# A change to a kernel

A Trainium2 kernel in raw Bass. Each change is traced through the code before it is run; then its result is given, and at the end why.

## The inputs

From the reference program:

~~~python
D_MODEL = 1024
BATCH = 1
SEQ = 256
DEPTH = 2
CTX_LEN = 256
GRID_W = 64
POOL_GROUPS = 4
POOL_WINDOWS = (2, 4, 8, 16)
POOL_GROUP_DIM = 64
POOL_WIDTH = POOL_GROUPS * POOL_GROUP_DIM
NA_HEADS = 4
NA_HEAD_DIM = 64
NA_WIDTH = NA_HEADS * NA_HEAD_DIM
NA_WIN_ROWS = 8
NA_WIN_COLS = 16
NA_QCOLS = 16
NA_KCOLS = NA_QCOLS + NA_WIN_COLS
SGU_GROUPS = 4
SGU_GROUP_DIM = 64
SGU_WIDTH = SGU_GROUPS * SGU_GROUP_DIM
SGU_CHUNK = 128
MLA_HEADS = 4
MLA_Q_RANK = 256
MLA_KV_RANK = 128
MLA_NOPE_DIM = 64
MLA_ROPE_DIM = 32
MLA_V_DIM = 64
MLA_WIDTH = MLA_HEADS * MLA_V_DIM
MLA_SCALE = (MLA_NOPE_DIM + MLA_ROPE_DIM) ** -0.5
ROPE_BASE = 10000.0
ATTN_Q_BLOCK = 128
MIX_WIDTH = POOL_WIDTH + NA_WIDTH + SGU_WIDTH + MLA_WIDTH
IN_A = POOL_WIDTH
IN_B = 3 * NA_WIDTH
IN_C = 2 * SGU_WIDTH
IN_D = MLA_Q_RANK + MLA_KV_RANK + MLA_ROPE_DIM
OFF_B = IN_A
OFF_C = OFF_B + IN_B
OFF_D = OFF_C + IN_C
IN_WIDTH = OFF_D + IN_D
N_EXPERTS = 16
N_EXPERT_GROUPS = 4
TOP_K = 2
D_EXPERT = 256
~~~

The reference program's inputs, by name, type and shape:

~~~text
x: float32 [1, 256, 1024]
c: float32 [1, 1024]
ctx: float32 [1, 256, 1024]
c_ctx: float32 [1024]
ada_w: float32 [2, 1024, 6144]
ada_b: float32 [2, 6144]
norm1_g: float32 [2, 1024]
norm2_g: float32 [2, 1024]
w_in: float32 [2, 1024, 1952]
w_out: float32 [2, 1024, 1024]
pool_w: float32 [2, 4, 64, 64]
pool_s: float32 [2, 256]
na_rpb: float32 [2, 4, 15, 31]
sgu_norm_g: float32 [2, 256]
sgu_w: float32 [2, 4, 128, 128]
sgu_b: float32 [2, 4, 128]
mla_q_norm_g: float32 [2, 256]
mla_w_uq: float32 [2, 256, 384]
mla_kv_norm_g: float32 [2, 128]
mla_w_ukv: float32 [2, 128, 512]
router_w: float32 [1024, 16]
router_b: float32 [16]
moe_w_gate: float32 [2, 16, 1024, 256]
moe_w_up: float32 [2, 16, 1024, 256]
moe_w_down: float32 [2, 16, 256, 1024]
final_g: float32 [1024]
~~~

## The kernel

This version passes the check below. Parts that the changes do not touch are left out, as marked.

~~~python
from contextlib import ExitStack
import numpy as np
import concourse.bass as bass
from concourse import mybir
F32 = mybir.dt.float32
F32R = mybir.dt.float32r
ALU = mybir.AluOpType
ACT = mybir.ActivationFunctionType
AX = mybir.AxisListType
P = 128
D = 1024
KC = D // P
S = 256
T = 2 * S
DEPTH = 2
# ... lines 16 to 32 left out
BW = 256
# ... lines 34 to 41 left out
C_ID, C_ONE, C_EPS, C_COS, C_SIN, C_FLIP, C_NEGM, C_INV, C_RANK = np.cumsum(
# ... lines 43 to 93 left out
def build(nc, a, out):
    with ExitStack() as ctx:
# ... lines 96 to 175 left out
        N = Region(area_at, area_size)
# ... lines 177 to 180 left out
        nh = N.sb("nh", [P, 2, T])
        I = Region(area_at + 4096, area_size - 4096)
# ... lines 183 to 215 left out
        mod_row = nc.alloc_sbuf_tensor_at("mod_row", [P, 2, BW], F32, offset=sgu_w_at)
        gap_row = nc.alloc_sbuf_tensor_at("gap_row", [P, 2, BW], F32, offset=area_at + 16384)
        norm_row = nc.alloc_sbuf_tensor_at("norm_row", [P, 2, BW], F32, offset=h_at + 4 * KC * T + 8 * D)
# ... lines 219 to 222 left out
        h_tok = [nc.alloc_sbuf_tensor_at(f"h_tok{i}", [P, 4, D], F32R, offset=h_at + 4 * KC * T * i) for i in range(2)]
# ... lines 224 to 241 left out
        ident = const[:, C_ID:C_ID + P]
        ones = const[:, C_ONE:C_ONE + P]
        eps = const[:, C_EPS:C_EPS + 1]
        bank = [ctx.enter_context(nc.psum_tensor(f"bank{i}", [P, 512], F32)) for i in range(8)]
# ... lines 246 to 256 left out
        ada_mm, m_row, m_turn, s_mod = sem("ada_mm"), sem("m_row"), sem("m_turn"), sem("s_mod")
# ... lines 258 to 276 left out
        s_const2, s_sel, s_pos, s_more, q_tok, q_ta, q_td = (sem(n) for n in (
            "s_const2", "s_sel", "s_pos", "s_more", "q_tok", "q_ta", "q_td"))
# ... lines 279 to 304 left out
            if RAW <= n < RAW + EARLY:
                return first_in[n - RAW], 16
            return loaded[n % RAW], 16 * (n // RAW + (n < RAW or n % RAW >= EARLY))
        def wide(block):
            return block[:, :, :].rearrange("p (k g) n -> p k (g n)", k=2)
        def quad(q):
            return [(q // QUADS, 4 * (q % QUADS) + g) for g in range(4)]
        W_COLS = [6, 7, 5, 4, 0, 1, 2, 3]
        W_SLOT = [0, 1, 2, 0, 1, 0, 1, 0]
# ... lines 314 to 320 stand in the diff
        ORDER = []
        for l in range(DEPTH):
            w_in_blocks = [(l, N_ADA + b) for b in range(N_WIN)]
            w_out_blocks = [(l, N_ADA + N_WIN + b) for b in range(N_WOUT)]
            order = quad(0) + quad(1) if l == 0 else []
            for n in range(N_WIN):
                order = order + [w_in_blocks[n]]
                if l == 1 and n == 1:
                    order = order + quad(IN_GAP[0]) + quad(IN_GAP[1])
# ... lines 330 to 338 stand in the diff
            return blocks_before(l) + l * SPLIT_PER_LAYER + r - N_ADA
        def raw_index(l, r):
            for n in range(DEPTH):
                before = blocks_before(n) + n * N_MOE + sum(len(o) for o in ORDER[:n])
                if (l, r) in ORDER[n]:
                    return before + ORDER[n].index((l, r))
            assert r == N_ADA + N_WIN + N_WOUT
            return blocks_before(l) + l * N_MOE + sum(len(o) for o in ORDER[:l + 1])
        def block_cols(r):
# ... lines 348 to 356 left out
                jobs += [("mla", pair, t) for pair in range(HEADS // 2) for t in (2, 3)]
            return jobs
        SMALL = 11
        SUM_BANK = [6, 3, 7, 3, 7]
        def roots_before(i):
            return i + (3 if i > 2 else 0)
        def units_before(l):
            return sum(len(combine_units(n)) for n in range(l))
        X_BANK = [4, 5, 6, 7, 1, 2, 4, 5]
# ... lines 366 to 372 stand in the diff
        SUM_STEPS = 2
        def strips(l, c):
            return [2 * s + c % 2 for s in range(2)] if streams(l) == 2 else [c % 4]
        JOBS = 16
        MIX_ORDER = [0, 1, 2, 3, 6, 4, 5, 7]
        MIX_BANK = {0: 0, 1: 1, 4: 7, 5: 2}
        MIX_PLACE = {0: 1, 1: 2, 4: 3, 5: 4}
        def mixed_by(l, c):
            kind, pair = ("na", c - 2) if c < 4 else ("mla", c - 6)
# ... lines 382 to 411 left out
        def dealt(tokens, nt, k):
            return tokens[:, 0:nt, :].rearrange("p t (r c f) -> p t r c f", r=2, c=4)[:, :, k // 4, :, k % 4 * 32:(k % 4 + 1) * 32]
        def turned(src, width):
            return src[:, 0:width].rearrange("p (t f c) -> p t c f", c=4, f=32)
        def gate_up(block, c):
            return block[:, :, :].rearrange("p (r c) n -> p r c n", r=2)[:, :, c, :]
        def order(role, e):
            return nth(role, e // 2, e % 2)
        def rounds(eng, l, one_round, skip, finish=None, rest=None):
            first = []
            def read_first():
                eng.wait_ge(s_more, l + 1)
                first.append(eng.value_load(more[0:1, 0:1], min_val=0, max_val=1))
# ... lines 425 to 474 left out
        def _(sp):
            def free_slot(l, p):
                if p >= (RAW if l else 8):
                    bl, br = ORDER[l][p - RAW]
# ... lines 479 to 483 left out
            def load_block(l, p):
                bl, r = ORDER[l][p]
# ... lines 486 to 527 left out
            for l in range(DEPTH):
                for p in range(RAW, len(ORDER[l])):
                    if p == ORDER[l].index((l, N_ADA + (4 if l else 3))):
                        small_loads(l)
                    free_slot(l, p)
                    if l and ORDER[l][p] == (l, 4 * (IN_GAP[1] % QUADS)):
                        sp.wait_ge(q_back[1], 16)
                    load_block(l, p)
                def one_round(k, l=l):
                    m, s0, n0 = round_start(l, k)
                    def load(role, i, j):
                        q, _ = raw_place(role, i, j)
                        if k == 0 and isinstance(i, int) and nth(role, i, j) <= RAW:
                            free_slot(l, len(ORDER[l]) + nth(role, i, j) - 1)
# ... lines 542 to 561 left out
                    def store_tokens():
                        for half in range(2):
                            cs = slice(half * 512, (half + 1) * 512)
                            sp.wait_ge(q_ta, l * KC + 4 * (half + 1))
# ... lines 566 to 610 left out
        def _(pool):
# ... lines 612 to 651 left out
            for l in range(DEPTH):
# ... lines 653 to 682 left out
                if l == 0:
                    pool.wait_ge(s_bcast, 32)
                    pool.wait_ge(s_ident, 16)
                    for s in range(2):
                        ins = pool.tensor_tensor(strip_sum[:, s, :], ident[:, 64 * s:64 * s + E], ident[:, 64 * s + 32:64 * s + 32 + E], ALU.add)
                    then(ins)
                    pool.tensor_tensor(strip_sum[:, 2, :], strip_sum[:, 0, :], strip_sum[:, 1, :], ALU.add)
                pool.wait_ge(s_mod, QUADS * l + 5)
# ... lines 691 to 766 left out
        def _(act):
# ... lines 768 to 770 left out
            def split(l, r):
# ... lines 772 to 786 left out
                act.activation(w_hi[slot][:, :, 0:w], raw[n % RAW][:, :, 0:w], ACT.Copy).then_inc(split_hi, 1)
            def split_part(l, p):
# ... lines 789 to 797 left out
                ins = act.activation(w_hi[slot][:, ks, :], raw[n % RAW][:, ks, :], ACT.Copy)
                ins.then_inc(split_hi if ks.stop == KC else part_hi, 1)
            def norm(i, width, which, l):
                ns = width // S
                if i == 0:
# ... lines 803 to 805 left out
                    act.activation(fold_t[:, :, :].rearrange("p t n -> p (t n)"), bank[6][:, :], ACT.Copy).then_inc(n_fold, 1)
# ... lines 807 to 816 left out
                else:
# ... lines 818 to 826 left out
                    def fold(t):
                        act.wait_ge(n_suu, before + 2 * t + 2)
                        act.activation(fold_t[:, t, :], bank[2][:, t * P:(t + 1) * P], ACT.Copy).then_inc(n_fold, 1)
# ... lines 830 to 845 left out
                    act.wait_ge(s_ident, 16)
                if i != 2:
                    act.activation(col[:, 0:width // P], bank[SUM_BANK[i]][:, 0:width // P], ACT.Sqrt, bias=eps,
                                   scale=1.0 / (32 * D) if i == 0 else 1.0 / D).then_inc(n_root, 1)
                if i == 0:
                    split(l, N_ADA)
                if which == 1:
                    act.wait_ge(r_sc, l + 1)
                    act.activation(score[:, 0:width // P, :], score[:, 0:width // P, :], ACT.Sigmoid).then_inc(r_sg, 1)
                    def high(k):
                        act.wait_ge(q_tok, l * KC + k + 1)
                        tokens = h_full if l < DEPTH - 1 else h_tok[0]
                        act.activation(dealt(tokens, width // P, k), turned(bank[TOK_BANK[k]], width), ACT.Copy).then_inc(q_ta, 1)
                    act.wait_ge(s_mod, QUADS * l + 5)
                    for k in range(KC):
                        act.wait_ge(n_x, i * KC + k + 1)
                        if k >= 2:
                            act.wait_ge(q_tok, l * KC + k - 1)
                        for s in range(ns):
                            act.activation(nh[:, k % 2, s * S:(s + 1) * S], nsq[:, k % 4, s * S:(s + 1) * S], ACT.Identity,
                                           bias=mod_of[l][:, s, 24 + k:24 + k + 1], scale=amp[:, 1, s, k:k + 1]).then_inc(n_h[i], 1)
                        if k:
                            high(k - 1)
                    high(KC - 1)
                    return
                act.wait_ge(s_mod, QUADS * l + 2)
                for k in range(KC):
# ... lines 873 to 879 left out
                    for s in range(ns):
                        act.activation(nh[:, k % 2, s * S:(s + 1) * S], nx[:, k % 2, s * S:(s + 1) * S], ACT.Identity,
                                       bias=mod_of[l][:, s, k:k + 1], scale=amp[:, 0, s, k:k + 1]).then_inc(n_h[i], 1)
                    act.wait_ge(n_h[i], ns * (k + 1))
                    act.activation(h_hi[:, k, 0:width], nh[:, k % 2, 0:width], ACT.Copy).then_inc(n_hi, 1)
# ... lines 885 to 902 left out
            for l in range(DEPTH):
                ns = streams(l)
                nt, width = 2 * ns, ns * S
                if l == 0:
                    for k in range(1, KC, 2):
                        act.wait_ge(s_xt, k + 1)
                        act.activation(x_t[:, k, :], bank[X_BANK[k]][:, :], ACT.Copy).then_inc(s_xev, 1)
# ... lines 910 to 917 left out
                for n in range(N_WIN):
# ... lines 919 to 924 left out
                    if n == 1:
                        act.activation(kv_low[:, :], bank[2][:, :], ACT.Copy)
# ... lines 927 to 933 left out
                    if n == 5:
                        for c in range(2):
                            last = act.activation(q_na[:, c, 0:width], bank[2 + c][:, 0:width], ACT.Copy, scale=NA_SCALE)
# ... lines 937 to 939 left out
                    if n == 2:
                        act.wait_ge(s_wt, l + 1)
                        act.activation(sgu_wt[:, :, :].rearrange("p g n -> p (g n)"), bank[5][:, :], ACT.Copy).then_inc(s_wte, 1)
# ... lines 943 to 947 left out
                    if n == 4:
                        for pair in range(2):
                            act.wait_ge(s_up, l * 7 + pair + 1)
                            for h2 in range(2):
                                ins = act.activation(q_mla[0:NOPE, 2 * pair + h2, 0:width], bank[4 + pair][NOPE * h2:NOPE * h2 + NOPE, 0:width],
                                                     ACT.Copy, scale=MLA_SCALE)
                            ins.then_inc(s_qe, 1)
                        if ns == 2:
                            act.wait_ge(s_up, l * 7 + 3)
                            for h in range(HEADS):
                                ins = act.activation(q_mla[NOPE:QK, h, S:T], bank[6][ROPE * h:ROPE * h + ROPE, S:T], ACT.Copy, scale=MLA_SCALE)
                            ins.then_inc(s_qe, 1)
                    if n == 6:
                        act.wait_ge(s_up, l * 7 + 5)
                        act.activation(k_mla[0:NOPE, 0, :], bank[4][0:NOPE, :], ACT.Copy)
                        act.activation(k_mla[0:NOPE, 1, :], bank[4][NOPE:P, :], ACT.Copy).then_inc(s_ke, 1)
                    if n == 6:
                        act.wait_ge(s_bias, 3 * l + 1)
                        act.wait_ge(s_go, l + 1)
                        act.activation(flip[:, :], const[:, C_FLIP:C_FLIP + P], ACT.Copy)
                        act.activation(bias_hi[:, :, :, :], na_bias[:, :, :, :], ACT.Copy).then_inc(s_bias, 1)
                    if n == 7:
                        act.activation(v_na[:, 0:2, :].rearrange("p t n -> p (t n)"), bank[2][:, :], ACT.Copy).then_inc(proj_ea, 1)
                        act.wait_ge(s_up, l * 7 + 6)
                        act.activation(k_mla[0:NOPE, 2, :], bank[4][0:NOPE, :], ACT.Copy)
                        act.activation(k_mla[0:NOPE, 3, :], bank[4][NOPE:P, :], ACT.Copy).then_inc(s_ke, 1)
                        act.wait_ge(s_up, l * 7 + 7)
                        act.activation(v_mla[:, 0:2, :].rearrange("p t n -> p (t n)"), bank[5][:, :], ACT.Copy)
                        act.activation(v_mla[:, 2:4, :].rearrange("p t n -> p (t n)"), bank[6][:, :], ACT.Copy).then_inc(s_ve, 1)
# ... lines 977 to 980 left out
                for i in range(n_jobs + 2):
# ... lines 982 to 989 left out
                    if 1 <= i <= n_jobs:
# ... lines 991 to 993 left out
                        act.activation(prob[q % 3][:, 0, 0:nk], prob[q % 3][:, 0, 0:nk], ACT.Copy,
                                       scale=stat[:, q % 4, 2, 0:1]).then_inc(t_na, 1)
                    if i >= 2:
# ... lines 997 to 1001 left out
                        act.activation(prob_t[q % 2][:, 0, 0:nkt, :].rearrange("p k n -> p (k n)"), bank[4][:, 0:nkt * P],
                                       ACT.Copy).then_inc(t_pa, 1)
# ... lines 1004 to 1006 left out
                for c in MIX_ORDER:
# ... lines 1008 to 1014 left out
                    act.activation(h_hi[:, c, 0:width], src, ACT.Identity if c < 2 else ACT.Copy, scale=scale).then_inc(m_hi, 1)
                act.dma_start(const2[:, :], a["const2"]).then_inc(s_const2, 16)
                def split_expert(l, k, role, i, j, last=False):
# ... lines 1018 to 1028 left out
                    act.activation(w_hi[slot][:, :, :], raw[q][:, :, :], ACT.Copy).then_inc(split_hi, 1)
# ... lines 1030 to 1034 left out
                def one_round(k, at_end=None, l=l):
                    m, s0, n0 = round_start(l, k)
                    def rows_out(i, j):
# ... lines 1038 to 1040 left out
                        act.activation(y_sb[par][:, 0:512], bank[6][:, :], ACT.Copy)
                        act.activation(y_sb[par][:, 512:1024], bank[7][:, :], ACT.Copy).then_inc(q_ya, 1)
                    def first_rows(half):
                        act.wait_ge(x_first_mm, half + 1)
                        act.activation(x_row[0][:, half * 512:(half + 1) * 512], bank[6 + half][:, :], ACT.Copy).then_inc(x_first, 1)
                    def tokens_in(i, j, half=None):
# ... lines 1047 to 1051 left out
                        for b in range(2) if half is None else (half,):
                            ins = act.activation(xg_hi[:, 4 * b:4 * b + 4, sl],
                                                 bank[2 * (j % 2) + b][:, :].rearrange("p (c n) -> p c n", n=SLOTS), ACT.Copy)
                        ins.then_inc(x_first_hi if half == 0 else x_hi, 1)
                    def step(i, j, e):
                        if e is None or 2 <= e < E:
                            rows_out(i, j - 2)
                        if e is None or 1 <= e <= E:
# ... lines 1060 to 1063 left out
                            act.activation(ht_hi[(j - 1) % 2][:, :, :].rearrange("p f n -> p (f n)"), bank[5][:, 0:2 * SLOTS],
                                           ACT.Copy).then_inc(q_th, 1)
# ... lines 1066 to 1098 left out
                def dense_round(k, at_end=None, l=l):
                    m, s0, n0 = round_start(l, k)
                    for e in range(E + 1):
                        if e == E - 1 and at_end:
                            at_end()
                        if e < 2:
                            for half in range(2):
                                act.wait_ge(g_hi, DENSE + 4 * k + 2 * e + half + 1)
                                for b in range(2):
                                    ins = act.activation(pair_hi[e][:, 4 * half + 2 * b:4 * half + 2 * b + 2, :].rearrange("p k n -> p (k n)"),
                                                         bank[2 * half + b][:, :], ACT.Copy)
# ... lines 1110 to 1114 left out
                        if e == 1:
                            act.wait_ge(d_tp, k + 1)
                            act.activation(onehot_t[:, 0:2, :].rearrange("p g n -> p (g n)"), bank[6][:, :], ACT.Copy).then_inc(d_ta, 1)
                        if e >= 1:
# ... lines 1119 to 1121 left out
                            act.wait_ge(used, (order(2, e - 3) if e >= 3 else 0) + s0)
                            act.activation(ht_hi[(e - 1) % 2][:, :, :].rearrange("p f n -> p (f n)"), bank[5][:, 0:2 * SLOTS],
                                           ACT.Copy).then_inc(q_th, 1)
# ... lines 1125 to 1128 left out
                        if e < E:
                            act.wait_ge(used, order(1, e) + s0)
# ... lines 1131 to 1134 left out
                def dense_rows(g, k, l=l):
# ... lines 1136 to 1138 left out
                    for n in range(2):
                        if g == 3 and n == 0:
                            act.wait_ge(d_half, k + 1)
                        else:
                            act.wait_ge(used, order(2, 4 * g + 3) + s0)
                        act.activation(y_hi[:, n * 512:(n + 1) * 512], bank[6 + n][:, :], ACT.Copy).then_inc(d_yh, 1)
# ... lines 1145 to 1154 left out
        def _(pe):
# ... lines 1156 to 1166 left out
            def rows_of(dst, column, n):
                for t in range(n):
                    ap = column[:, t:t + 1].to_broadcast([P, P])
                    ins = pe.transpose(dst[:, t * P:(t + 1) * P], ap, ident)
                return ins
            def modulate_rows(q, dst, k):
                l, j = quad(q)[k // 2]
                if k % 2 == 0:
                    pe.wait_ge(*landed(raw_index(l, j)))
                for g in range(4):
                    ins = pe.matmul(dst[32 * g:32 * g + 32, 0:BW], c_pad[:, k, :], wide(raw_of(l, j))[:, k % 2, g * BW:(g + 1) * BW],
                                    start=(k == 0), stop=(k == KC - 1))
                if k == KC - 1:
                    ins.then_inc(ada_mm, 1)
            def modulate(q, dst):
                for k in range(KC):
                    modulate_rows(q, dst, k)
            def turn(q, dst):
                pe.wait_ge(m_row, q + 1)
                rows = rows_buffer(q)
                for c in range(2):
                    ins = pe.transpose(dst[:, BW + c * P:BW + (c + 1) * P], rows[:, q % 2, c * P:(c + 1) * P], ident)
                ins.then_inc(m_turn, 1)
            def norm(i, width):
                n = width // P
                if i == 0:
# ... lines 1193 to 1202 left out
                    for k in range(4):
                        modulate_rows(1, bank[START_BANK[1]], k)
# ... lines 1205 to 1208 left out
                    turn(0, bank[START_BANK[0]])
# ... lines 1210 to 1212 left out
                if i == 0:
                    for k in range(4, KC):
                        modulate_rows(1, bank[START_BANK[1]], k)
                    turn(1, bank[START_BANK[1]])
            def combine(l, u):
# ... lines 1218 to 1226 left out
                for c in range(4):
                    k = 4 * half + c
                    ins = pe.transpose(bank[4 + u % 3][:, c * P:(c + 1) * P], y_back[:, t, 0, k * P:(k + 1) * P], ident)
# ... lines 1230 to 1253 left out
            def tile_row(t):
                pe.wait_ge(n_rstd, roots_before(2) + t + 1)
                pe.transpose(bank[7][:, t * P:(t + 1) * P], rstd[:, t:t + 1].to_broadcast([P, P]), ident).then_inc(n_bc, 1)
            gate_and_up = bank[4][:, :].rearrange("p (r n) -> p r n", r=2)
            pe.wait_ge(s_ident, 16)
            def rest(k):
                for c in range(KC):
                    pe.wait_ge(d_x, KC * (k - 1) + c + 1)
                    for t in range(2):
                        ins = pe.transpose(tile_half(t, c // 4)[:, (c % 4) * P:(c % 4 + 1) * P], x_t[:, c, t * P:(t + 1) * P], ident)
                    ins.then_inc(f_y, 1)
            for l in range(DEPTH):
                ns = streams(l)
                nt, width = 2 * ns, ns * S
                if l == 0:
                    pe.wait_ge(s_xin, 64)
                    for k in range(KC):
                        if k >= 6:
                            pe.wait_ge((s_xevd, s_xev)[k % 2], 1)
                        for t in range(4):
                            ins = pe.transpose(bank[X_BANK[k]][:, t * P:(t + 1) * P], x_tok[t][:, k * P:(k + 1) * P], ident)
                        ins.then_inc(s_xt, 1)
                    pe.wait_ge(s_vecin, 32)
                    pe.transpose(bank[0][:, 0:112], raw_vec[0][0:112, :], ident[0:112, 0:112])
                    pe.transpose(bank[0][:, 112:N_VEC], raw_vec[1][0:N_VEC - 112, :], ident[0:N_VEC - 112, 0:N_VEC - 112]).then_inc(s_xt, 1)
                else:
                    modulate(IN_GAP[0], bank[GAP_BANK[0]])
                    turn(IN_GAP[0], bank[GAP_BANK[0]])
# ... lines 1282 to 1284 left out
                    modulate(IN_GAP[1], bank[GAP_BANK[1]])
# ... lines 1286 to 1308 left out
                def after_block(n, l=l):
                    if n == 2:
                        pe.wait_ge(s_small, l * (16 * SMALL) + 16 * SMALL)
                        for g in range(4):
                            ins = pe.transpose(bank[5][:, g * P:(g + 1) * P], sgu_w[:, g, :], ident)
                        ins.then_inc(s_wt, 1)
                        pe.wait_ge(proj_ea, l * 6 + 2)
                        if l:
                            pe.wait_ge(s_mod, IN_GAP[1] + 1)
# ... lines 1318 to 1357 left out
                if l == 0:
                    pe.wait_ge(s_mod, 2)
                for n in range(N_WIN):
# ... lines 1361 to 1368 left out
                    def between(n=n):
                        if l and n == 2:
                            turn(IN_GAP[1], bank[GAP_BANK[1]])
                        if n - 1 in AFTER_BLOCK[l]:
                            turn(AFTER_BLOCK[l][n - 1], bank[7])
# ... lines 1374 to 1400 left out
                    if n in AFTER_BLOCK[l]:
                        q = AFTER_BLOCK[l][n]
                        if q > min(AFTER_BLOCK[l].values()):
                            pe.wait_ge(s_mod, q)
# ... lines 1405 to 1408 left out
                def scores(i, l=l):
# ... lines 1410 to 1415 left out
                    if i == jobs.index(("mla", 0, 0)):
# ... lines 1417 to 1435 left out
                def turn_prob(q, l=l):
# ... lines 1437 to 1439 left out
                    for hd in range(2):
# ... lines 1441 to 1443 left out
                        for kt in range(4 if jobs[q][2] < 2 else 2):
                            ins = pe.transpose(bank[4 + hd][:, kt * P:(kt + 1) * P], prob[q % 3][:, hd, kt * P:(kt + 1) * P], ident)
# ... lines 1446 to 1460 left out
                def mix(c, l=l, nt=nt, width=width):
# ... lines 1462 to 1464 left out
                    else:
                        for t in range(nt):
                            ins = pe.transpose(dst[:, t * P:(t + 1) * P], sgu_v[:, t, (c % 2) * P:(c % 2 + 1) * P], ident)
# ... lines 1468 to 1471 left out
                for i in range(n_jobs + 3):
# ... lines 1473 to 1478 left out
                    if i == 0 and 7 in AFTER_BLOCK[l]:
                        turn(AFTER_BLOCK[l][7], bank[7])
                    if i == 1:
                        pe.wait_ge(s_mod, IN_ATTENTION[l])
                        modulate(IN_ATTENTION[l], bank[7])
                    if i == 2:
                        turn(IN_ATTENTION[l], bank[7])
                    if i == n_jobs:
                        pe.wait_ge(s_pool, l + 1)
                        pe.wait_ge(s_mod, IN_ATTENTION[l] + 1)
                        pe.wait_ge(t_ex, 2 * (j0 + n_jobs - 1))
                        mix(0)
                        mix(1)
                        mix(4)
# ... lines 1493 to 1498 stand in the diff
                                        start=(c < 4 // ns), stop=(c >= KC - 4 // ns))
                    return ins
                for b in range(N_WOUT):
                    r = N_ADA + N_WIN + b
                    wait_split(l, r)
                    s = slot_of(r)
                    for c in range(2):
                        for n, k in enumerate(MIX_ORDER):
                            if b == 0 and c == 0:
# ... lines 1508 to 1510 left out
                        if b == N_WOUT - 1 and c == 0:
# ... lines 1512 to 1516 left out
                            for t in range(nt):
                                pe.matmul(bank[0][:, t * E:(t + 1) * E], col[0:E, 56 + t // 2:57 + t // 2].to_broadcast([E, P]),
                                          ident[0:E, 0:E], start=True, stop=True)
                    ins.then_inc(used, 1)
                    if b == 2:
                        pe.wait_ge(s_rw, l + 1)
                        pe.wait_ge(o_ev, l * KC + 4)
                        for c in range(4):
                            router_strips(c)
                        for k in range(KC):
                            ins = pe.matmul(bank[0][0:E, 0:2], rw_in[:, k, :], mod_of[l][:, :, 24 + k], start=(k == 0), stop=(k == KC - 1))
                        ins.then_inc(r_cs, 1)
                pe.wait_ge(n_acc, (l + 1) * 6)
# ... lines 1530 to 1535 stand in the diff
                def strip_sums(l=l, nt=nt):
                    pe.wait_ge(r_le, l + 1)
                    for t in range(nt):
# ... lines 1539 to 1546 stand in the diff
                    chosen, ne = (sel, E) if l < DEPTH - 1 else (grank, 4)
                    pe.matmul(bank[0][:, 0:nt * ne], const2[:, C2_TRI:C2_TRI + P], chosen[:, 0:nt, :], start=True, stop=False,
                              skip_group_check=True)
                    for d in range(1, nt + 1):
                        ins = pe.matmul(bank[0][:, d * ne:(nt + 1) * ne], ones, chosen[:, 0:nt + 1 - d, :], start=False, stop=(d == nt),
                                        skip_group_check=True)
                    ins.then_inc(s_pos, 1)
                for k in range(KC):
# ... lines 1555 to 1573 stand in the diff
                    else:
                        pe.wait_ge(q_td, 8 if half else 6)
                def one_round(k, at_end=None, l=l, nt=nt):
                    m, s0, n0 = round_start(l, k)
                    def first_rows(half):
                        pe.wait_ge(q_p, 1)
                        for t in range(nt):
                            ins = pe.matmul(bank[6 + half][:, :], onehot[:, t, 0:SLOTS].bitcast(F32), h_full[:, t, half * 512:(half + 1) * 512],
                                            start=(t == 0), stop=(t == nt - 1))
# ... lines 1583 to 1592 left out
                    def tokens(i, j, half=None):
# ... lines 1594 to 1597 left out
                        for b in range(2) if half is None else (half,):
                            for c in range(4):
                                ins = pe.transpose(bank[2 * (j % 2) + b][:, c * SLOTS:(c + 1) * SLOTS],
                                                   x_row[j % 2][:, (4 * b + c) * P:(4 * b + c + 1) * P], ident)
# ... lines 1602 to 1613 left out
                                ins = product(bank[6 + n][:, :], ht_hi[j % 2][:, f, :], ht_lo[j % 2][:, f, :],
                                              wh[:, f, cs], wl[:, f, cs], f == 0, f == 1)
                        ins.then_inc(used, 1)
                    def step(i, j, e):
                        if e is None or e >= 2:
                            down(i, j - 2, e if e is None else e - 2)
                        if e is None or 1 <= e <= E:
                            pe.wait_ge(q_m, 2 * i + (m * E + j))
                            if m or e != 1:
# ... lines 1623 to 1629 stand in the diff
                        if e is None or 0 < e < E - 1:
                            if j == 1 and (e is None or e < E - 4):
                                pe.wait_ge(i_row, i + (m * (E // 2) + 3))
                            tokens(i, j + 1)
                        if e is None or e < E:
                            for role in range(2):
                                pe.wait_ge(split_lo, nth(role, i, j) + s0)
                                if role == 0:
                                    if m or e != 0:
                                        pe.wait_ge(q_m, 2 * i + (m * E + j))
                                    if e == 0 and k == 0:
                                        pe.wait_ge(x_first_hi, 1)
                                        pe.wait_ge(x_first_lo, 1)
                                    else:
                                        pe.wait_ge(x_hi, 2 * i + (m * E + j + 1))
                                        pe.wait_ge(x_lo, 2 * i + (m * E + j + 1))
                                if role == 1 and e == 0:
                                    if k == 0:
                                        tokens(0, 0, 1)
# ... lines 1649 to 1656 stand in the diff
                                    sl = slice((j % 2) * SLOTS, (j % 2 + 1) * SLOTS)
# ... lines 1658 to 1671 stand in the diff
                    tokens(0, 0, None if k else 0)
                    if k == 0:
                        first_rows(1)
                        row_numbers(1, bank[2])
                    steps(pe, step, 2, k, at_end, 4)
                def skip(k, n, l=l):
                    m, s0, n0 = round_start(l, k)
                    pe.wait_ge(used, s0)
                    pe.sem_inc(used, N_MOE * n)
                    for sem_ in (g_hi, g_lo, q_t):
                        pe.sem_inc(sem_, E * n)
                def dense_round(k, at_end=None, l=l, nt=nt):
                    m, s0, n0 = round_start(l, k)
                    def gather(i, part):
                        for half in range(2):
# ... lines 1687 to 1692 left out
                            for c in range(4 * half, 4 * half + 4):
                                for t in range(nt):
                                    ins = pe.matmul(bank[c // 2][:, (c % 2) * 2 * SLOTS:(c % 2 + 1) * 2 * SLOTS],
                                                    h_tok[part][:, t, c * P:(c + 1) * P],
# ... lines 1697 to 1702 left out
                    for e in range(E + 1):
# ... lines 1704 to 1714 left out
                        if e == 1:
                            for g in range(4):
                                for t in range(nt):
                                    ins = pe.transpose(bank[6 + g // 2][:, (g % 2) * S + t * P:(g % 2) * S + (t + 1) * P],
                                                       onehot_g[:, t, g * SLOTS:(g + 1) * SLOTS].bitcast(F32), ident)
# ... lines 1720 to 1726 left out
                        if e >= 1:
# ... lines 1728 to 1733 left out
                            for f in range(2):
                                ins = pe.transpose(bank[5][:, f * P:(f + 1) * P], hid_m[:, f * P:(f + 1) * P], ident)
                            ins.then_inc(q_t, 1)
                        if e < E:
                            for role in range(2):
                                pe.wait_ge(split_lo, order(role, e) + s0)
# ... lines 1740 to 1749 left out
                def dense_down(e, k, l=l):
                    m, s0, n0 = round_start(l, k)
                    pe.wait_ge(split_lo, order(2, e) + s0)
# ... lines 1753 to 1792 left out
        def _(dve):
# ... lines 1794 to 1816 left out
            def take_rows(q, src):
                dve.wait_ge(ada_mm, q + 1)
                if q >= 2:
                    dve.wait_ge(m_turn, q - 1)
                rows = rows_buffer(q)
                dve.tensor_copy(rows[:, q % 2, :], src[:, 0:BW]).then_inc(m_row, 1)
            def take_modulation(q, src):
                dve.wait_ge(m_turn, q + 1)
                l, v = q // QUADS, q % QUADS
                m = v * KC
                for s in range(2):
                    ins = dve.tensor_tensor(mod_of[l][:, s, m:m + KC].rearrange("p (g c) -> p g c", c=2),
                                            src[:, BW:2 * BW].rearrange("p (c g r) -> p g c r", c=2, r=32)[:, :, :, s],
                                            vec[:, V_ADAB + 48 * l + m:V_ADAB + 48 * l + m + KC].rearrange("p (g c) -> p g c", c=2), ALU.add)
                if v in (1, 4):
                    then(ins)
                    gain = V_N1 if v == 1 else V_N2
                    for s in range(2):
                        ins = dve.scalar_tensor_tensor(amp[:, v // 4, s, :], mod_of[l][:, s, m:m + KC], 1.0,
                                                       vec[:, gain + KC * l:gain + KC * (l + 1)], ALU.add, ALU.mult)
                ins.then_inc(s_mod, 1)
                dve.wait_ge(s_mod, q + 1)
            def norm(i, width, before_modulation=None):
# ... lines 1840 to 1842 left out
                if i == 0:
                    take_rows(0, bank[START_BANK[0]])
# ... lines 1845 to 1850 left out
                def low(k):
                    dve.wait_ge(n_hi, i // 2 * KC + k + 1)
                    dve.tensor_tensor(h_lo[:, k, 0:width], nh[:, k % 2, 0:width], h_hi[:, k, 0:width].bitcast(F32),
# ... lines 1854 to 1905 left out
            for l in range(DEPTH):
# ... lines 1907 to 1915 left out
                else:
                    for r in range(HL - 1):
                        split(l, N_ADA + r)
                    take_rows(IN_GAP[0], bank[GAP_BANK[0]])
                    take_modulation(IN_GAP[0], bank[GAP_BANK[0]])
# ... lines 1921 to 1927 left out
                def before_modulation():
                    take_modulation(0, bank[START_BANK[0]])
                    take_rows(1, bank[START_BANK[1]])
                    take_modulation(1, bank[START_BANK[1]])
                norm(2 * l, T, None if l else before_modulation)
                if l:
                    take_rows(IN_GAP[1], bank[GAP_BANK[1]])
# ... lines 1935 to 1938 left out
                for n in range(N_WIN):
                    if l and n == 2:
                        take_modulation(IN_GAP[1], bank[GAP_BANK[1]])
                    if n - 1 in AFTER_BLOCK[l]:
                        take_modulation(AFTER_BLOCK[l][n - 1], bank[7])
# ... lines 1944 to 2010 left out
                    if n in AFTER_BLOCK[l]:
                        take_rows(AFTER_BLOCK[l][n], bank[7])
# ... lines 2013 to 2021 left out
                def low_mix(c):
                    n = MIX_ORDER.index(c)
# ... lines 2024 to 2033 left out
                for i in range(n_jobs + 2):
                    if i == 1 and 7 in AFTER_BLOCK[l]:
                        take_modulation(AFTER_BLOCK[l][7], bank[7])
                    if i == 2:
                        take_rows(IN_ATTENTION[l], bank[7])
                    if i == 3:
                        take_modulation(IN_ATTENTION[l], bank[7])
# ... lines 2041 to 2108 left out
                dve.wait_ge(r_lt, l + 1)
                dve.tensor_copy(logit_t[:, :], bank[1][:, 0:S]).then_inc(r_le, 1)
                i = 2 * l + 1
                dve.wait_ge(n_root, roots_before(i) + 1)
                dve.reciprocal(rstd[:, 0:nt], col[:, 0:nt]).then_inc(n_rstd, 1)
                dve.wait_ge(n_bc, roots_before(i) + 1)
                def scaled(k):
                    if k >= 4:
                        dve.wait_ge(n_h[i], ns * (k - 3))
                    dve.tensor_tensor(nsq[:, k % 4, 0:width], x_t[:, k, 0:width], bank[7][:, 0:width], ALU.mult).then_inc(n_x, 1)
                def low(k):
                    dve.wait_ge(q_ta, l * KC + k + 1)
                    dve.tensor_tensor(dealt(h_tok[1], nt, k), turned(bank[TOK_BANK[k]], width),
                                      dealt(h_tok[0], nt, k).bitcast(F32), ALU.subtract).then_inc(q_td, 1)
                se, sl, ro, ga = sel[:, 0:nt, :], slot[:, 0:nt, :], row[:, 0:nt, :], gates[:, 0:nt, :]
                rk, cm = rank[:, 0:nt, :], cmp[:, 0:nt, :]
                ne = E if l < DEPTH - 1 else 4
                def take_positions():
                    dve.wait_ge(s_pos, l + 1)
                    then(dve.tensor_copy(placed[:, 0:nt + 1, 0:ne], bank[0][:, 0:(nt + 1) * ne].rearrange("p (t e) -> p t e", e=ne)))
                    dst, of = (sl, se) if l < DEPTH - 1 else (slot_g[:, :, :], grank[:, 0:nt, :])
                    then(dve.scalar_tensor_tensor(dst, placed[:, 0:nt, 0:ne], 1.0, of, ALU.add, ALU.mult))
                    then(dve.tensor_scalar(dst, dst, -1.0, None, ALU.add))
                    if l < DEPTH - 1:
                        one_hot(0)
# ... lines 2134 to 2191 left out
                    then(dve.tensor_tensor(four(se), four(rk), by_group, ALU.mult))
                if l < DEPTH - 1:
                    rows_of_choices()
                    take_positions()
                else:
                    for k in LOW_FIRST:
                        low(k)
                    take_positions()
                    for k in LOW_LATER:
# ... lines 2201 to 2206 stand in the diff
                split_expert(l, 0, 1, 0, 0)
                def further_rounds_and_rows(l=l, nt=nt, ne=ne, se=se, cm=cm, ro=ro, ga=ga):
                    then(dve.tensor_reduce(col[:, 60:61], placed[:, nt, 0:ne], AX.X, ALU.max))
                    for k in range(1, ROUNDS[l]):
                        ins = dve.tensor_scalar(col[:, 60 + k:61 + k], col[:, 60:61], k * SLOTS + 0.5, None, ALU.is_gt)
                    then(ins)
                    dve.tensor_copy(more[:, 0:ROUNDS[l] - 1], col[:, 61:60 + ROUNDS[l]]).then_inc(s_more, 1)
                def one_round(k, at_end=None, l=l):
                    m, s0, n0 = round_start(l, k)
# ... lines 2216 to 2225 left out
                        ins.then_inc(x_first_lo if half == 0 else x_lo, 1)
                    def step(i, j, e):
                        if e is None or 1 <= e <= E:
                            dve.wait_ge(q_th, 2 * i + (m * E + j))
                            p = (j - 1) % 2
                            dve.tensor_tensor(ht_lo[p][:, :, :].rearrange("p f n -> p (f n)"), bank[5][:, 0:2 * SLOTS],
                                              ht_hi[p][:, :, :].rearrange("p f n -> p (f n)").bitcast(F32), ALU.subtract).then_inc(q_tl, 1)
                        if e is None or 1 <= e < E:
                            split_expert(l, k, 2, i, j - 1)
# ... lines 2235 to 2243 stand in the diff
                            dve.wait_ge(q_s, 2 * i + (m * E + j + 1))
                            dve.wait_ge(q_t, 2 * i + (m * E + j))
                            dve.wait_ge(i_row, i + (k * (E // 2) + 1))
                            dve.scalar_tensor_tensor(hid_m[:, :], bank[4][:, FE:2 * FE], gate_slot[:, bass.ds(2 * i + j, 1)], hid_g[:, :],
                                                     ALU.mult, ALU.mult).then_inc(q_m, 1)
                        if j == 0 and (e is None or e < E - 4):
                            row_numbers(k, i + 2, bank[0])
                        if e is None or e < E - 1:
                            split_expert(l, k, 1, i, j + 1)
                    if k:
                        row_numbers(k, 0, bank[0])
                        split_expert(l, k, 0, 0, 0)
# ... lines 2256 to 2261 stand in the diff
                        further_rounds_and_rows()
                        tokens_in(0, 0, 1)
                    steps(dve, step, 2, k, at_end, 4)
                def skip(k, n, l=l):
                    m, s0, n0 = round_start(l, k)
                    dve.wait_ge(used, s0)
                    dve.sem_inc(split_lo, N_MOE * n)
                    dve.sem_inc(q_p, E // 2 * n)
                    for sem_ in (x_lo, q_m, q_tl):
# ... lines 2271 to 2362 left out
~~~

## The check

Each version is built for the chip and then run in the instruction-level simulator with its race detector on. The run must end, and the outputs must be finite and agree with the reference within bounds. A version can fail by a data race, a semaphore race, a deadlock, NaN or inf, wrong values, a read of memory that it has not written, or a refusal by the build. The simulator fills memory that was never written with NaN and refuses most reads of bytes that still belong to an earlier tile.

## Change 1, to the kernel above

~~~diff
--- before.py
+++ after.py
@@ -314,7 +314,7 @@
         OUT_SLOT = [0, 1, 2, 1]
         AFTER_BLOCK = [{2: 2, 3: 3, 4: 4, 5: 5, 6: 6}, {}]
         IN_ATTENTION = [7, 11]
-        IN_NORM, NORM_BANK = 8, 5
+        IN_NORM, NORM_BANK = [8, None], 5
         IN_GAP, GAP_BANK = [9, 10], [0, 6]
         SPLIT_AFTER = [{1: (3,)}, {1: (3,), 2: (4,), 3: (5,), 4: (6,), 5: (7,)}]
         SPLIT_FIRST = [{3: 4, 4: 5, 5: 6, 6: 7}, {}]
@@ -330,9 +330,9 @@
                 if n in AFTER_BLOCK[l]:
                     order = order + quad(AFTER_BLOCK[l][n])
             order = order + quad(IN_ATTENTION[l]) + w_out_blocks
-            ORDER.append(order if l else order + quad(IN_NORM))
+            ORDER.append(order + quad(IN_NORM[l]) if IN_NORM[l] else order)
         def rows_buffer(q):
-            return norm_row if q == IN_NORM else gap_row if q in IN_GAP else mod_row
+            return norm_row if q in IN_NORM else gap_row if q in IN_GAP else mod_row
         def streams(l):
             return 2 if l < DEPTH - 1 else 1
         def split_index(l, r):
@@ -366,7 +366,7 @@
         START_BANK = [0, 3]
         FIRST_PART = [3, 1]
         PARTS = 4
-        TOK_BANK = [4, 5, 6, 1, 2, 3, 7, 4]
+        TOK_BANK = [4, 6, 1, 2, 3, 4, 7, 2]
         LOW_FIRST, LOW_LATER = [0, 3, 4, 5], [1, 2, 6, 7]
         SPLIT_THIRD = 5
         SQUARE_AT = [0, 1, 2, 3, 1, 2, 3, 1]
@@ -1493,6 +1493,11 @@
                     if i == n_jobs + 1:
                         pe.wait_ge(t_ex, 2 * (j0 + n_jobs))
                         mix(5)
+                def norm_step(k, l=l):
+                    if IN_NORM[l]:
+                        if k == 0:
+                            pe.wait_ge(s_mod, IN_NORM[l])
+                        modulate_rows(IN_NORM[l], bank[NORM_BANK], k)
                 def router_strips(c, l=l, ns=ns):
                     for s, g in enumerate(strips(l, c)):
                         ins = pe.matmul(bank[1][32 * g:32 * g + E, 0:S], rwa[:, c, s, :], x_t[:, c, s * S:(s + 1) * S],
@@ -1530,6 +1535,7 @@
                 column_sums(bank[3], nsq[:, 0, :], 0, nt, False).then_inc(n_suc, 1)
                 pe.wait_ge(o_ev, l * KC + 7)
                 router_strips(6)
+                norm_step(0)
                 pe.wait_ge(n_sqc, (l + 1) * KC)
                 column_sums(bank[3], nsq[:, SQUARE_AT[7], :], 7, nt, True).then_inc(n_suc, 1)
                 router_strips(7).then_inc(r_lt, 1)
@@ -1539,8 +1545,11 @@
                         ins = pe.matmul(bank[2][:, t * E:(t + 1) * E], logit_t[:, (t % 2) * P:(t % 2 + 1) * P],
                                         strip_sum[:, t // 2 if ns == 2 else 2, :], start=True, stop=True)
                     ins.then_inc(r_lg, 1)
+                norm_step(1)
                 norm(2 * l + 1, width)
                 strip_sums()
+                norm_step(2)
+                norm_step(3)
                 def positions(l=l, nt=nt):
                     pe.wait_ge(s_const2, 16 * (l + 1))
                     pe.wait_ge(s_sel, l + 1)
@@ -1555,19 +1564,21 @@
                     pe.wait_ge(n_h[2 * l + 1], ns * (k + 1))
                     if k == 6:
                         pe.wait_ge(n_x, (2 * l + 2) * KC)
+                    if k == 5:
+                        pe.wait_ge(q_ta, l * KC + 1)
+                        if l == DEPTH - 1:
+                            pe.wait_ge(q_td, 1)
                     if k == 7:
-                        pe.wait_ge(q_td if l == DEPTH - 1 else q_ta, 1)
+                        pe.wait_ge(q_ta, l * KC + 4)
+                        if l == DEPTH - 1:
+                            pe.wait_ge(q_td, 2)
                     for t in range(nt):
                         ins = pe.transpose(bank[TOK_BANK[k]][:, t * P:(t + 1) * P], nh[:, k % 2, t * P:(t + 1) * P], ident)
                     ins.then_inc(q_tok, 1)
                     if k == KC - 3:
                         positions()
-                    if l == 0 and k >= 3:
-                        if k == 3:
-                            pe.wait_ge(q_ta, 2)
-                        modulate_rows(IN_NORM, bank[NORM_BANK], k - 3)
-                if l == 0:
-                    modulate_rows(IN_NORM, bank[NORM_BANK], KC - 3)
+                    if k < 4:
+                        norm_step(4 + k)
                 def wait_copies(part, half, l=l):
                     if part == 0:
                         pe.wait_ge(q_ta, l * KC + 4 * (half + 1))
@@ -1623,7 +1634,7 @@
                                 pe.wait_ge(q_th, 2 * i + (m * E + j - 1))
                                 pe.wait_ge(q_tl, 2 * i + (m * E + j - 1))
                             if e == 1 and k == 0:
-                                pe.wait_ge(s_mod, IN_NORM + 1)
+                                pe.wait_ge(s_mod, IN_NORM[0] + 1)
                             for f in range(2):
                                 ins = pe.transpose(bank[5][:, f * P:(f + 1) * P], hid_m[:, f * P:(f + 1) * P], ident)
                             ins.then_inc(q_t, 1)
@@ -1649,8 +1660,6 @@
                                     pe.wait_ge(i_row, m * (E // 2) + 2)
                                     tokens(i, j + 1)
                                     if k == 0:
-                                        modulate_rows(IN_NORM, bank[NORM_BANK], KC - 2)
-                                        modulate_rows(IN_NORM, bank[NORM_BANK], KC - 1)
                                         pe.wait_ge(x_hi, 1)
                                         pe.wait_ge(x_lo, 1)
                                 for c in range(4 * role, 4 * role + 4):
@@ -1658,14 +1667,14 @@
                                     ins = product(gate_and_up, xg_hi[:, c, sl], xg_lo[:, c, sl],
                                                   gate_up(w_hi[role], c % 4), gate_up(w_lo[role], c % 4), c == 0, c == KC - 1)
                                 ins.then_inc(used, 1)
-                        if k == 0 and e == 0:
-                            turn(IN_NORM, bank[NORM_BANK])
                         if j == 0 and (e is None or e < E - 4):
                             row_numbers(i + 2, bank[0])
                     if k == 0:
                         pe.wait_ge(q_ta, KC)
                         first_rows(0)
                     row_numbers(0, bank[0])
+                    if k == 0:
+                        turn(IN_NORM[l], bank[NORM_BANK])
                     if k:
                         row_numbers(1, bank[2])
                     pe.wait_ge(i_row, m * (E // 2) + 1)
@@ -2201,6 +2210,7 @@
                         low(k)
                 if l < DEPTH - 1:
                     one_hot(1)
+                    take_rows(IN_NORM[l], bank[NORM_BANK])
                     row_numbers(0, 0, bank[0])
                 else:
                     gates_of_tokens()
@@ -2235,9 +2245,6 @@
                         if e is None or e < E - 1:
                             tokens_in(i, j + 1)
                             split_expert(l, k, 0, i, j + 1)
-                        if k == 0 and e == 0:
-                            take_rows(IN_NORM, bank[NORM_BANK])
-                            take_modulation(IN_NORM, bank[NORM_BANK])
                         if e == E - 1:
                             split_expert(l, k, 2, i, j, last=True)
                         if e is None or e < E:
@@ -2256,6 +2263,8 @@
                         split_expert(l, k, 1, 0, 0)
                     if k:
                         row_numbers(k, 1, bank[2])
+                    if k == 0:
+                        take_modulation(IN_NORM[l], bank[NORM_BANK])
                     tokens_in(0, 0, None if k else 0)
                     if k == 0:
                         row_numbers(0, 1, bank[2])
~~~

### Trace

1. The diff, hunk by hunk.
- `IN_NORM` becomes `[8, None]`; `NORM_BANK` stays 5.
- `ORDER` appends `quad(IN_NORM[l])` only when it is set; `rows_buffer` tests membership.
- `TOK_BANK` goes from `[4, 5, 6, 1, 2, 3, 7, 4]` to `[4, 6, 1, 2, 3, 4, 7, 2]`. `LOW_FIRST` and `LOW_LATER` stay.
- PE gets `norm_step(k)`: wait `s_mod` at k=0, then `modulate_rows` into bank 5.
- `norm_step(0)` follows `router_strips(6)`; 1, 2 and 3 surround `norm` and `strip_sums`.
- The token loop gets waits at k=5 and k=7; `norm_step(4 + k)` runs for k<4; the old `modulate_rows` calls go.
- `s_mod` wait is now `IN_NORM[0] + 1`. Two late `modulate_rows` calls and the turn at e=0 go; the turn now follows `row_numbers(0, bank[0])`.
- DVE: `take_rows` follows `one_hot(1)`; `take_modulation` precedes the first `tokens_in`.

2. Names and order. Quads 0 and 1 come from `order` at l=0, 2 to 6 from `AFTER_BLOCK[0]`, 7 from `IN_ATTENTION[0]`, and 8 is appended. At l=1, `IN_NORM[1]` is `None`, so nothing is appended, as before. `q in [8, None]` is true only for 8. These hunks give the old values.

3. Are all eight chunks of quad 8 multiplied once? `norm_step` runs with 0, 1, 2, 3, then 4+0 to 4+3. k=0 has start and k=7 has stop with `ada_mm`. The wait is `s_mod` >= 8, which quads 0 to 7 supply; quad 7 is taken during attention. Raw blocks are the last of `ORDER[0]`, and their slots depend on earlier blocks. It closes.

4. Does anything share bank 5 during that group, which now spans from `router_strips(6)` to token k=3? The new `TOK_BANK` has no 5. `column_sums` goes to bank 3, strips to bank 1, logits to bank 2, the broadcast to bank 7, positions to bank 0. The w_out output banks are in left-out lines; `o_ev` >= 7 covers seven of eight evictions, so whether chunk 7 sits in bank 5 cannot be settled. The next other bank 5 writer is the `hid_m` transpose at e=1, behind `s_mod` >= 9, which the DVE posts after reading bank 5.

5. Handshake for quad 8, l=0. PE: `first_rows(0)`, `row_numbers(0, bank[0])`, then `turn(8)`, which waits `m_row` >= 9. DVE: `one_hot(1)`, `take_rows(8)` (waits `ada_mm` >= 9, given at token k=3, and `m_turn` >= 7), then `row_numbers(0, 0, bank[0])`. PE's turn needs only `take_rows`, already ahead in DVE order. Then `take_modulation` waits `m_turn` >= 9, given before PE's wait on `i_row` for tokens. There is no cycle. `norm_row` starts 16384 + 8192 bytes past `h_at`, beyond the 16 KiB of `h_tok[0]`; h_lo's last PE readers are the w_out matmuls, before `ada_mm` 9 in PE order. It closes.

6. Reuse inside the token loop. Banks by k: 0:4, 1:6, 2:1, 3:2, 4:3, 5:4, 6:7, 7:2. Bank 4 returns at k=5: `q_ta` >= l*8+1 is `high(0)`, and at l=1 `q_td` >= 1 is `low(0)`, first of `LOW_FIRST`. Bank 2 returns at k=7: `q_ta` >= l*8+4 is `high(3)`, and `q_td` >= 2 is `low(0)`, `low(3)`. Both close. A cycle? `low(3)` needs `high(3)`, which needs q_tok 4 of the layer, issued well before k=7. No cycle.

7. Earlier contents of the banks. Bank 1 (router logits) at k=2: `r_le` is posted after the DVE copy and `strip_sums` waits on it. Bank 2 at k=3: the logits are consumed before `r_sc`, on which ACT waits before its first `nh`. Bank 3 at k=4: the square root read precedes `n_root`. These close.

8. Who writes the token banks after the loop at l=1? DVE order there is `low` for 0, 3, 4, 5, then `take_positions()`, then `low` for 1, 2, 6, 7. Each `low(k)` reads `turned(bank[TOK_BANK[k]], width)`. Old banks of the later four: 5, 6, 7, 4. New banks: 6, 1, 7, 2. So banks 1 and 2 now stay in use by the DVE until `low(2)` (the sixth `q_td`) and `low(7)` (the eighth).

9. The dense round's `gather` writes `bank[c // 2]` for c in `range(4 * half, 4 * half + 4)`: half 0 writes banks 0 and 1, half 1 writes banks 2 and 3. What holds it back? `wait_copies(part, half)`: for part 0 it is only `q_ta` >= l*KC + 4*(half+1), that is 12 for half 0 and 16 for half 1. `q_ta` counts ACT's `high` copies. Only the other part has `q_td` >= 6 or 8.

10. Can part 0 of the gather run before `low(2)`? At half 0 c=2, PE writes bank 1. The `q_ta` wait says ACT has read it, nothing about the DVE. The one-hot operand comes from `slot_g`, produced in `take_positions`, ahead of `LOW_LATER`; that orders the gather after `low` of 0, 3, 4, 5 only. In the old table those four held banks 4, 1, 2, 3, exactly the gather's banks, so that order sufficed. Now `low(2)` on bank 1 and `low(7)` on bank 2 fall on the far side.

11. Could another wait cover it? The lines 1687 to 1692 of `gather` and where the one-hot of groups is signalled are left out. The printed split between part 0 (`q_ta`) and part 1 (`q_td` 6 and 8) exists so that part 0 need not wait for the later lows. Part 1 comes after part 0 for the same banks, so its wait is too late. The diff alters neither `wait_copies` nor `LOW_FIRST`.

12. Effect. A DVE read of a PSUM bank with a TensorE write in flight on the same quadrants is what the Trainium skill's PSUM page calls a bank collision, an error with wrong data in the colliding read. Here the bytes overlap as well: `low(2)` reads bank 1 columns 0 to 255 and c=2 writes there. Wrong values could also follow in `h_tok[1]`, but the detector sees the unordered pair first.

13. Weighing. Steps 2, 3, 5, 6 and 7 close. Step 4 leaves bank 5 against the last w_out chunk unsettled. The main finding is in layer 1: the gather into banks 1 and 2 against `low(2)` and `low(7)`, ordered by no printed wait. The forecast is a data race in PSUM.

Verdict before the run: it fails with a data race (chance of passing: 12 in 100).

### Result

The version failed with a data race.

~~~text
PsumBankConflict: PSUM bank conflict (core 0): PE WRITE(bank1) and the earlier DVE READ(bank1) both use PSUM bank 1, partitions 0-31, and nothing orders them: the earlier instruction is DVE instruction #649 and engine PE is only synchronized with DVE instructions through #647.
Prior Instruction I-14460 : DVE TensorTensor wait:S[q_ta]>=11 out=[dt.float32r@h_tok1_157_set+64:[[4096, 128], [1024, 2], [128, 4], [1, 32]]] in=[dt.float32@bank1_set:[[512, 128], [128, 2], [1, 4], [4, 32]], dt.float32@h_tok0_156_set+64:[[4096, 128], [1024, 2], [128, 4], [1, 32]]] op=AluOpType.subtract  update:S[q_td]++1
Current Instruction I-10565 :  PE Matmult out=[dt.float32@bank1_set:[[512, 128], [1, 256]]] in=[dt.float32r@onehot_g_143_set:[[1024, 128], [1, 256]], dt.float32r@h_tok0_156_set+256:[[4096, 128], [1, 128]]] start_tensor_calc=True stop_tensor_calc=False tile_size=(128, 128) tile_position=(0, 0) 
~~~

## Trying a fix

Step 10 found it: the wait `S[q_ta]>=11` marks the DVE read as layer 1's `low(2)` on bank 1. DVE #649 lies past #647, the last one PE is synchronized with. `low(7)` on bank 2 has the same slip. Both belong in `LOW_FIRST`, before `take_positions()`.

~~~diff
--- before.py
+++ after.py
@@ -368,5 +368,5 @@
         PARTS = 4
         TOK_BANK = [4, 6, 1, 2, 3, 4, 7, 2]
-        LOW_FIRST, LOW_LATER = [0, 3, 4, 5], [1, 2, 6, 7]
+        LOW_FIRST, LOW_LATER = [0, 3, 2, 4, 7], [1, 5, 6]
         SPLIT_THIRD = 5
         SQUARE_AT = [0, 1, 2, 3, 1, 2, 3, 1]
~~~

All reads of banks 1, 2 and 3 now precede the positions behind the gather's one-hot. The prefix 0, 3 keeps both token-loop `q_td` waits true, and the first six lows still include chunks 0 to 3, so `q_td` >= 6 holds. `low(7)` waits for PE's k=7, which needs only `low(0)` and `low(3)`, so no cycle appears. Later reads use banks 6, 4 and 7, all already late before. Left-out users of the order or a hidden bank 5 fault remain the risk. Chance of passing: 86 in 100.

The patched version passed the check.

The pass confirms that taking `low(2)` and `low(7)` before `take_positions()` removes the race, a cure with the change kept whole; the patched version was not run on a chip. In layer 1 the DVE now runs `take_positions()` only after `low(7)`, and so after ACT's copy of the last chunk, `high(7)`. Moving `low(5)` later was not tested alone. "all already late before" holds for the kernel before the change; the failing version read bank 4 only in `LOW_FIRST`.

## Why change 1 failed

TensorE may rewrite a PSUM bank, on the quadrants that it writes, only after the last reader of those quadrants on every engine. In layer 1 the DVE reads each token bank after ACT, so `q_ta` cannot stand for both. Before the change, `LOW_FIRST` covered banks 1, 2 and 3, and the one-hot made from the positions carried that order to PE. On a chip, if the accesses meet, the Trainium skill's PSUM page gives an error, and mostly wrong data for the colliding read; if the gather's write comes first, `low(2)` reads overwritten bytes, since both use bank 1 columns 0 to 255.

The trace in hindsight. The forecast was right, with the right pair: steps 8 to 10 decided it. Step 10 is false in "exactly the gather's banks": the four were 4, 1, 2, 3 and the gather writes 0, 1, 2, 3; the conclusion holds, because no token bank is 0. Step 11 rested on left-out lines 1687 to 1692; the message shows that no wait there covers `low(2)`. Step 4's doubt over bank 5 and the last w_out chunk is settled for the simulator, since the patched version keeps the same `norm_step` code and passed. The race of `low(7)` on bank 2 was never reported by a run; it is likely, and the patched version orders that read too.

To carry over. When a bank table shared by several layers is permuted, list for each layer every engine that reads each bank and in what order, and check that the next writer is ordered after all of those reads, by its own wait or through a chain of waits such as the one over the positions, and not only after the first engine's copy.
